# A change to a kernel

A Trainium2 kernel in raw Bass. Each change is traced through the code before it is run; then its result is given, and at the end why.

## The inputs

From the reference program:

~~~python
D_MODEL = 1024
BATCH = 1
SEQ = 256
DEPTH = 1
ATT_HEADS = 8
ATT_HEAD_DIM = 64
ATT_WIDTH = ATT_HEADS * ATT_HEAD_DIM
MOBA_BLOCK = 256
MOBA_TOPK = 3
MOBA_QBLOCK = 16
ROPE_THETA = 10000.0
HGRN_HEADS = 4
HGRN_KEY_DIM = 128
HGRN_VAL_DIM = 128
HGRN_FDIM = HGRN_HEADS * HGRN_KEY_DIM
HGRN_VDIM = HGRN_HEADS * HGRN_VAL_DIM
HGRN_CHUNK = 64
N_EXPERTS = 32
TOP_K = 4
D_EXPERT = 1024
SWIGLU_LIMIT = 7.0
SWIGLU_ALPHA = 1.702
MOE_BLOCK = 128
RMS_EPS = 1e-6
NEG = -1e30
IN_WIDTHS = [ATT_WIDTH, ATT_WIDTH, ATT_WIDTH,
             HGRN_FDIM, HGRN_FDIM, HGRN_VDIM, HGRN_VDIM,
             D_MODEL, D_MODEL]
D_IN = sum(IN_WIDTHS)
IN_SPLITS = list(np.cumsum(IN_WIDTHS)[:-1].tolist())
kernel_name = 'hybrid_moba_hgrn2_moe_block'
_drawn_inputs = setup_inputs
def setup_inputs(seed: int = 0) -> dict:
    key = jax.random.key(seed)
    ks = jax.random.split(key, 16)
    f32 = jnp.float32
    nrm = lambda k, shape, s: jax.random.normal(k, shape, f32) * s
    return {
        'x': jax.random.normal(ks[0], (BATCH, SEQ, D_MODEL), f32),
        'norm1_w': 1.0 + nrm(ks[1], (DEPTH, D_MODEL), 0.02),
        'w_in': nrm(ks[2], (DEPTH, D_MODEL, D_IN), D_MODEL ** -0.5),
        'moba_up': nrm(ks[3], (DEPTH, ATT_WIDTH, D_MODEL), ATT_WIDTH ** -0.5),
        'hgrn_lb_logits': nrm(ks[4], (DEPTH + 1, HGRN_FDIM), 0.1),
        'hgrn_norm_w': 1.0 + nrm(ks[5], (DEPTH, HGRN_VDIM), 0.02),
        'hgrn_up': nrm(ks[6], (DEPTH, HGRN_VDIM, D_MODEL), HGRN_VDIM ** -0.5),
        'w_out': nrm(ks[7], (DEPTH, D_MODEL, D_MODEL), D_MODEL ** -0.5),
        'norm2_w': 1.0 + nrm(ks[8], (DEPTH, D_MODEL), 0.02),
        'router_w': nrm(ks[9], (DEPTH, D_MODEL, N_EXPERTS), D_MODEL ** -0.5),
        'router_b': nrm(ks[10], (DEPTH, N_EXPERTS), 0.01),
        'w_gate_up': nrm(ks[11], (DEPTH, N_EXPERTS, D_MODEL, 2 * D_EXPERT), D_MODEL ** -0.5),
        'b_gate_up': nrm(ks[12], (DEPTH, N_EXPERTS, 2 * D_EXPERT), 0.01),
        'w_down': nrm(ks[13], (DEPTH, N_EXPERTS, D_EXPERT, D_MODEL), D_EXPERT ** -0.5),
        'b_down': nrm(ks[14], (DEPTH, N_EXPERTS, D_MODEL), 0.01),
        'final_norm_w': 1.0 + nrm(ks[15], (D_MODEL,), 0.02),
    }
def setup_inputs(seed=0):
    import zlib
    import numpy as np
    out = dict(_drawn_inputs(seed))
    spreads = {}
    factors = {'hgrn_lb_logits': 3.13,
     'hgrn_norm_w': 2.697,
     'b_gate_up': 8.0,
     'b_down': 8.0,
     'final_norm_w': 2.867}
    for name, (base, spread) in spreads.items():
        noise = np.random.default_rng([zlib.crc32(name.encode()), seed]).standard_normal(out[name].shape)
        drawn = base * np.exp(spread * noise) if base else spread * noise
        out[name] = __import__('jax').numpy.asarray(drawn.astype(out[name].dtype))
    for name, factor in factors.items():
        out[name] = (out[name] * factor).astype(out[name].dtype)
    return out
~~~

## The kernel

This version passes the check below. Parts that the changes do not touch are left out, as marked.

~~~python
import concourse.bass as bass
from concourse import mybir
from contextlib import ExitStack
F32 = mybir.dt.float32
F32R = mybir.dt.float32r
I32 = mybir.dt.int32
ALU = mybir.AluOpType
ACT = mybir.ActivationFunctionType
AX = mybir.AxisListType
P = 128
T = 256
TT = T // P
D = 1024
KD = D // P
HEADS, DH = 8, 64
GH, GK = 4, 128
CHUNK = 64
E = 32
# ... lines 19 to 27 left out
CYCLE = 5
SCALE = DH ** -0.5
# ... lines 30 to 38 left out
PIECES = [(FB, 1, "dve", ("C", 0), None), (QB, 0, "dve", ("C", 1), None), (QB, 1, "dve", ("B", 1), "f0")] + \
# ... lines 40 to 42 left out
    [(what, j, "dve", ("A", j % 2), "va1" if n < 2 else GATES[n - 2][0]) for n, (_, what, j) in enumerate(GATES)] + \
# ... lines 44 to 47 left out
AT_PIECE = {(p[0], p[1]): n for n, p in enumerate(PIECES)}
# ... lines 49 to 52 left out
def bank_units():
    u = [("rows", "dve")] + [(f"xT{tt}{j}", "act" if j else "dve") for tt in range(TT) for j in range(2)]
    u += [("f0", "act"), ("f1", "act"), ("q0", "dve"), ("q1", "dve")]
    u += [("qa0", "act"), ("D", "dve"), ("qa1", "act"), ("L6", "act"), ("X", "act")]
# ... lines 57 to 75 left out
AT_UNIT = {name: n for n, (name, _) in enumerate(UNITS)}
BANK_OF = [OWN_BANK.get(name, n % BANKS) for n, (name, _) in enumerate(UNITS)]
# ... lines 78 to 82 left out
class Steps:
    def __init__(self, eng, own):
        self.eng, self.own, self.count, self.last = eng, own, {}, None
    def did(self, ins, sem=None, by=1):
        sem = self.own if sem is None else sem
        key = sem.name
        self.count[key] = self.count.get(key, 0) + by
        ins.then_inc(sem, by)
        self.last = (sem, self.count[key])
    def settle(self):
        self.eng.wait_ge(*self.last)
def hybrid_block(nc, A, out):
    ctx = ExitStack()
    with ctx:
        def sb(name, shape, dt=F32):
            return ctx.enter_context(nc.sbuf_tensor(name, shape, dt))
        def sem(name):
            return ctx.enter_context(nc.semaphore(name))
# ... lines 101 to 124 left out
        XN = sb("XN", [P, TT, D])
        M = sb("M", [P, 13 * 1024])
        S = sb("S", [P, 8, 4096])
        X = sb("X", [P, TT, D])
# ... lines 129 to 132 left out
        SMALL = sb("SMALL", [P, 640])
# ... lines 134 to 140 left out
        SF = S[:].rearrange("p s n -> p (s n)")
        wr8 = [S[:, 8 - RING + s, :].rearrange("p (k n) -> p k n", k=KD) for s in range(RING)]
        wr4 = [S[:, 8 - RING + s, :].rearrange("p (k n) -> p k n", k=4) for s in range(RING)]
# ... lines 144 to 171 left out
        FW = mpage(6)
        SELT = sb("SELT", [P, T])
        hTe = mpage(0).rearrange("p (k s) -> p k s", k=KD)
        Y = mpage(1)
        gate, up = mpage(2)[:, 0:512], mpage(2)[:, 512:1024]
        sg, act = mpage(3)[:, 0:512], mpage(3)[:, 512:1024]
        actT = [mpage(4)[:, 512 * b:512 * b + 512].rearrange("p (c s) -> p c s", c=4) for b in range(2)]
        selT = SELT[:]
# ... lines 180 to 183 left out
        slots = [S[:, s, :] for s in range(8)] + [mpage(8, 4), EXTRA[:]]
# ... lines 185 to 189 left out
        ss, rstd, eps = SMALL[:, 0:2], SMALL[:, 2:4], SMALL[:, 4:5]
# ... lines 191 to 198 left out
        ssp = SMALL[:, 111:115].rearrange("p (t n) -> p t n", t=TT)
        ssb = SMALL[:, 115:117]
# ... lines 201 to 217 left out
        PS = [ctx.enter_context(nc.psum_tensor(f"PS{b}", [P, 512], F32)) for b in range(BANKS)]
        acc = [[PS[2 * t + n] for n in range(2)] for t in range(TT)]
        gu = [PS[4], PS[5]]
        gath, multi = PS[6], PS[7]
# ... lines 222 to 227 left out
        moe_small_loaded, bias_loaded, fw_loaded = sem("moe_small_loaded"), sem("bias_loaded"), sem("fw_loaded")
# ... lines 229 to 231 left out
        act_step, dve_step, pool_step = sem("act_step"), sem("dve_step"), sem("pool_step")
# ... lines 233 to 240 left out
        dx_ready, dx_exp, mix_step = sem("dx_ready"), sem("dx_exp"), sem("mix_step")
        round_moved, fin_step = sem("round_moved"), sem("fin_step")
        smax_ready, exp_ready, prob_ready = sem("smax_ready"), sem("exp_ready"), sem("prob_ready")
        osq_ready, rms_ready, sig_ready, yb_ready, mix_ready = (
            sem(n) for n in ("osq_ready", "rms_ready", "sig_ready", "yb_ready", "mix_ready"))
        root2_ready, rstd2_ready, xn2_ready = sem("root2_ready"), sem("rstd2_ready"), sem("xn2_ready")
# ... lines 247 to 254 stand in the diff
        hT_hi_ready, hT_lo_ready = sem("hT_hi_ready"), sem("hT_lo_ready")
        mix_hi_ready, mix_lo_ready = sem("mix_hi_ready"), sem("mix_lo_ready")
        ya_lo_ready, o_ready, o_hi_ready = sem("ya_lo_ready"), sem("o_ready"), sem("o_hi_ready")
        first_loaded, cst_loaded, router_loaded = sem("first_loaded"), sem("cst_loaded"), sem("router_loaded")
        slot_loaded = [sem(f"slot_loaded{s}") for s in range(SLOTS)]
        last_loaded = sem("last_loaded")
        weights_used = sem("weights_used")
        selw_ready = sem("selw_ready")
        sel_ready, selT_filled, selT_drained = sem("sel_ready"), sem("selT_filled"), sem("selT_drained")
        gath_filled, hTe_ready = sem("gath_filled"), sem("hTe_ready")
        gu_filled, gu_drained = sem("gu_filled"), sem("gu_drained")
        gate_ready, sigm_ready, act_ready = sem("gate_ready"), sem("sigm_ready"), sem("act_ready")
        up_ready = sem("up_ready")
        actT_filled, actT_ready = sem("actT_filled"), sem("actT_ready")
        y_filled, y_ready, moe_done = sem("y_filled"), sem("y_ready"), sem("moe_done")
# ... lines 270 to 284 left out
        wdn = A["w_down"].rearrange("l e (h p c) n -> (l e) h p (c n)", p=P, c=4)
        gu_slot = [w.rearrange("p (k n) -> p k n", k=2) for w in slots]
        dn_slot = [w.rearrange("p (k n) -> p k n", k=4) for w in slots]
# ... lines 288 to 290 left out
        def slot_src(e, m):
            src = wgu[e + m // 4, m % 4] if m < 8 else wdn[e + (m - 8) // 2, m % 2]
# ... lines 293 to 300 left out
        def _(sp):
            for tt in range(TT):
                sp.dma_start(X[:, tt, :], A["x"][0, tt * P:(tt + 1) * P, :]).then_inc(x_loaded[tt], 16)
            sp.dma_start(CST[:, 0:128], A["cst"][:, 0:128]).then_inc(ident_loaded, 16)
            def load(e, j, m):
                slot = ring(j, m)[0]
                sp.dma_start(slots[slot], slot_src(e, m)).then_inc(slot_loaded[slot], 16)
            for n, what in enumerate(LOADS):
                if what == GB1:
                    load(0, 0, 9)
                if what == "mu":
                    filled(sp, "kT1")
                    load(0, 0, 0)
                if what == "wo0":
                    filled(sp, "ya1")
                    load(0, 0, 1)
                if what == "wo1":
                    sp.wait_ge(yb_ready, 1)
                    load(0, 0, 3)
                if n >= RING:
                    filled(sp, last_unit[LOADS[n - RING]])
                s = n % RING
                dst = wr4[s] if what in ("mu", "hu") else wr8[s]
                if n == 0:
                    sp.dma_start(dst[:, :, 0:256], load_src[what][:, :, 0:256]).then_inc(first_loaded, 16)
                    sp.dma_start(dst[:, :, 256:512], load_src[what][:, :, 256:512]).then_inc(w_loaded[s], 16)
                else:
                    sp.dma_start(dst, load_src[what]).then_inc(w_loaded[s], 16)
                if n == 1:
                    sp.dma_start(CST[:, 128:], A["cst"][:, 128:]).then_inc(cst_loaded, 16)
                    sp.dma_start(MSK[:], A["lmask"].rearrange("p (m t) -> p m t", t=CHUNK)).then_inc(lmask_loaded, 16)
            filled(sp, "hu3")
            load(0, 0, 5)
            sp.wait_ge(mix_ready, 1)
            load(0, 0, 8)
            filled(sp, "wo10")
            for m in (2, 6):
                load(0, 0, m)
            filled(sp, "wo11")
            for m in (4, 7):
                load(0, 0, m)
            def used(p, m):
                if m >= 8 and m % 2:
                    sp.wait_ge(y_filled, p * 2 + (m - 8) // 2 + 1)
                elif m % 4 == 3:
                    sp.wait_ge(gu_filled, (p * 2 + m // 4) * 2 + 2)
                else:
                    sp.wait_ge(weights_used, p * 8 + (m - m // 4 if m < 8 else 6 + (m - 8) // 2) + 1)
# ... lines 349 to 355 left out
            with sp.Fori(0, 2) as c:
                for j in range(1, CYCLE + 1):
                    load_pair(c * CYCLE + j, c * (2 * CYCLE) + 2 * j, j)
            for j in range(1, CYCLE):
                load_pair(2 * CYCLE + j, 4 * CYCLE + 2 * j, j)
            last = E // 2 - 1
# ... lines 362 to 370 stand in the diff
                with sp.Fori(1, ROUNDS) as r:
                    with sp.If(most > r * CAP):
                        for m in range(12):
                            if m < SLOTS:
                                n = PER_ROUND[m] * SLOTS - SLOTS + m
                                used(r * (E // 2) + (n // 12 - E // 2), n % 12)
                            else:
                                used(r * (E // 2), m - SLOTS)
                            load(0, 0, m)
# ... lines 380 to 386 stand in the diff
            sp.wait_ge(out_stored, 16 * 2 * TT)
        @block.gpsimd
        def _(pool):
            st = Steps(pool, pool_step)
            st.did(nc.gpsimd.memset(reset, 1.0))
# ... lines 392 to 395 left out
            for raw, units, done in ((qraw, "qa", q_roped), (kraw, "ka", k_roped)):
                for tt in range(TT):
# ... lines 398 to 401 left out
                    cs = rcos[:, tt, :].unsqueeze(1).to_broadcast([P, HEADS, 32])
                    sn = rsin[:, tt, :].unsqueeze(1).to_broadcast([P, HEADS, 32])
                    st.settle()
                    for f in range(2):
                        nc.gpsimd.tensor_tensor(t1[:, :, f, :], r4[:, :, f, :], cs, ALU.mult)
# ... lines 407 to 410 left out
                    st.did(nc.gpsimd.tensor_tensor(r4[:, :, 1, :], t1[:, :, 1, :], t2[:, :, 1, :], ALU.add), done)
# ... lines 412 to 415 left out
        def _(se):
            st = Steps(se, act_step)
# ... lines 418 to 422 left out
            def root(dst, src, scale):
                return nc.scalar.activation(dst, src, ACT.Sqrt, bias=eps, scale=scale)
            se.wait_ge(eps_ready, 1)
            st.did(nc.scalar.activation(ssb[:, 0:1], eps, ACT.Sqrt))
            for tt in range(TT):
                se.wait_ge(x_loaded[tt], 16)
                st.did(nc.scalar.activation(XN[:, tt, :], X[:, tt, :], ACT.Square, accum_out=ss[:, tt:tt + 1]))
                st.settle()
                st.did(root(rroot[:, tt:tt + 1], ss[:, tt:tt + 1], 1.0 / D), root_ready)
# ... lines 432 to 444 left out
            for tt in range(TT):
                filled(se, f"xT{tt}1")
                for a in range(4):
                    ins = nc.scalar.activation(HT1[:, 4 + a, P * tt:P * tt + P], bank(f"xT{tt}1")[:, P * a:P * a + P],
                                               ACT.Copy, scale=n1w[:, 4 + a:5 + a])
# ... lines 450 to 468 left out
            def decays(n):
# ... lines 470 to 474 left out
                nc.scalar.activation(d4[:, :, 0, :], d4[:, :, 0, :], ACT.Exp, scale=-1.0)
# ... lines 476 to 514 left out
            def exps(h):
                se.wait_ge(smax_ready, h + 1)
                s = SM[:, h % 4, :]
                nc.scalar.activation(s[:, 0:128], s[:, 0:128], ACT.Exp, bias=nmx[:, 2 * h:2 * h + 1], scale=SCALE,
                                     accum_out=rsum[:, 2 * h:2 * h + 1])
                st.did(nc.scalar.activation(s[:, 128:384], s[:, 128:384], ACT.Exp, bias=nmx[:, 2 * h + 1:2 * h + 2],
                                            scale=SCALE, accum_out=rsum[:, 2 * h + 1:2 * h + 2]), exp_ready)
# ... lines 522 to 530 left out
            for j in range(2):
                filled(se, f"o{j}")
                nc.scalar.activation(sq[:, 512 * j:512 * j + 512], bank(f"o{j}")[:], ACT.Square).then_inc(osq_ready, 1)
# ... lines 534 to 588 left out
            def squares(tt, n):
                c = slice(512 * n, 512 * n + 512)
                wait_drained(se, f"wo{tt}{n}")
                st.did(nc.scalar.activation(XN[:, tt, c], X[:, tt, c], ACT.Square, accum_out=ssp[:, tt, n:n + 1]))
                st.settle()
                if n == 0:
                    st.did(nc.scalar.activation(ssb[:, tt:tt + 1], ssp[:, tt, 0:1], ACT.Identity, bias=eps, scale=1.0 / D))
                else:
                    st.did(nc.scalar.activation(rroot[:, tt:tt + 1], ssp[:, tt, 1:2], ACT.Sqrt,
                                                bias=ssb[:, tt:tt + 1], scale=1.0 / D), root2_ready)
# ... lines 599 to 610 left out
            se.dma_start(FW, A["final_norm_w"].unsqueeze(0).to_broadcast([P, D])).then_inc(fw_loaded, 16)
            se.wait_ge(lgmax_ready, 1)
            for tt in range(TT):
                st.did(nc.scalar.activation(cum[:, tt, :], lg[:, tt, :], ACT.Exp, bias=nm4[:, tt:tt + 1]), lgexp_ready)
            st.settle()
            nc.scalar.copy(nm4, nm4).then_inc(y_ready, 1)
            se.wait_ge(bias_ready, 1)
            se.dma_start(DN_B, A["b_down"][0]).then_inc(moe_small_loaded, 16)
            def expert(i, b):
                for half in range(2):
                    se.wait_ge(gate_ready, 2 * i + half + 1)
                    c = slice(256 * half, 256 * half + 256)
                    nc.scalar.activation(sg[:, c], gate[:, c], ACT.Sigmoid, scale=ALPHA).then_inc(sigm_ready, 1)
            def drain_y(i, b):
                se.wait_ge(y_filled, i + 1)
                rows = slice(64 * b, 64 * b + 64)
                nc.scalar.copy(Y[rows, 0:512], multi[0:64, :])
                nc.scalar.copy(Y[rows, 512:1024], multi[64:128, :]).then_inc(y_ready, 1)
            def pair(p, last=False):
                expert(p * 2, 0)
                se.wait_ge(selT_filled, p + 1)
                nc.scalar.copy(selT, gath[:, 0:T]).then_inc(selT_drained, 1)
# ... lines 633 to 639 stand in the diff
            se.wait_ge(rounds_ready, 1)
            most = se.value_load(CMI[0:1, 0:1], min_val=0, max_val=T)
            with se.Fori(0, E // 2 - 1) as p:
                pair(p)
            pair(E // 2 - 1, last=True)
            with se.If(most > CAP):
                with se.Fori(1, ROUNDS) as r:
                    with se.If(most > r * CAP):
                        with se.Fori(0, E // 2) as p:
                            pair(r * (E // 2) + p)
            nc.scalar.activation(ssb[:, 0:1], eps, ACT.Sqrt)
# ... lines 651 to 673 stand in the diff
            v = nc.vector
            def drain(name, ins):
                st.did(ins, drained_by["dve"])
            st.did(v.memset(eps, EPS), eps_ready)
            def unit_norm(tt):
                ve.wait_ge(root_ready, tt + 1)
                st.did(v.reciprocal(rstd[:, tt:tt + 1], rroot[:, tt:tt + 1]))
                st.settle()
                st.did(v.tensor_scalar(XN[:, tt, :], X[:, tt, :], rstd[:, tt:tt + 1], None, ALU.mult), xn_ready)
# ... lines 683 to 716 left out
            for h in range(GH):
                c = slice(T * h, T * h + T)
# ... lines 719 to 723 left out
            def silu(j):
                ve.wait_ge(sgq_ready, j + 1)
                c = slice(512 * j, 512 * j + 512)
# ... lines 727 to 786 left out
            st.did(v.tensor_scalar(SMALL[:, 608:609], eps, 1.0, None, ALU.mult), qk_ready)
# ... lines 788 to 795 left out
            take_level("D", DIAG)
# ... lines 797 to 840 left out
            for j in range(2):
                wait_drained(ve, f"ms{j}")
                c = slice(512 * j, 512 * j + 512)
                st.did(v.reciprocal(rms[:, c], rms[:, c]))
            ve.wait_ge(dve_step, st.count[dve_step.name])
            for h in range(GH):
                c = slice(T * h, T * h + T)
# ... lines 848 to 864 left out
            for j in range(4):
                c = slice(512 * j, 512 * j + 512)
# ... lines 867 to 873 left out
            for j in range(4):
                c = slice(512 * j, 512 * j + 512)
# ... lines 876 to 883 left out
            st.did(v.tensor_scalar(SMALL[:, 609:610], eps, 1.0, None, ALU.mult), mix_ready)
            def residual(tt, n):
# ... lines 886 to 893 left out
            def chosen(tt):
                ve.wait_ge(root2_ready, tt + 1)
                st.did(v.reciprocal(rstd[:, tt:tt + 1], rroot[:, tt:tt + 1]), rstd2_ready)
# ... lines 897 to 899 left out
                drain(f"lg{tt}", v.scalar_tensor_tensor(out=lt, in0=bank(f"lg{tt}")[:, 0:E], scalar=rstd[:, tt:tt + 1], in1=RB,
# ... lines 901 to 917 left out
            def first_places(tt):
# ... lines 919 to 923 left out
                for f in range(2):
                    ins = v.tensor_scalar(sel[:, tt, CAP * f:CAP * f + CAP], iota[:, 0:CAP], posm[:, tt, f:f + 1],
                                          rstd[:, tt:tt + 1], ALU.is_equal, ALU.mult)
# ... lines 927 to 933 left out
            residual(0, 0)
            residual(1, 0)
            residual(0, 1)
            turned_in(0)
            chosen(0)
            residual(1, 1)
# ... lines 940 to 944 left out
            def select(e):
                for tt in range(TT):
                    for f in range(2):
                        ins = v.tensor_scalar(sel[:, tt, CAP * f:CAP * f + CAP], iota[:, 0:CAP],
                                              posm[:, tt, bass.ds(e + f, 1)], rstd[:, tt:tt + 1],
# ... lines 950 to 961 left out
            def drain_gathered(p):
                for part, src in enumerate((gath, multi if isinstance(p, int) and p == 0 else gu[0])):
                    ve.wait_ge(gath_filled, p * 2 + part + 1)
                    v.tensor_tensor(hTe[:, 4 * part:4 * part + 4, :], src[:].rearrange("p (k s) -> p k s", k=4),
                                    n2w[:, 4 * part:4 * part + 4].unsqueeze(2).to_broadcast([P, 4, P]),
                                    ALU.mult).then_inc(hTe_ready, 1)
            def activate(i, half):
                c = slice(256 * half, 256 * half + 256)
                ve.wait_ge(gu_filled, i * 2 + half + 1)
                g2 = gu[half][:].rearrange("p (n f) -> p n f", f=2)
                v.tensor_scalar(gate[:, c], g2[:, :, 0], LIMIT, None, ALU.min).then_inc(gate_ready, 1)
                v.tensor_scalar(up[:, c], g2[:, :, 1], LIMIT, -LIMIT, ALU.min, ALU.max).then_inc(gu_drained, 1)
                ve.wait_ge(gu_drained, i * 2 + half + 3)
                v.scalar_tensor_tensor(out=up[:, c], in0=up[:, c], scalar=1.0, in1=gate[:, c],
                                       op0=ALU.add, op1=ALU.mult).then_inc(up_ready, 1)
                ve.wait_ge(up_ready, i * 2 + half + 1)
                ve.wait_ge(sigm_ready, i * 2 + half + 1)
                v.tensor_tensor(act.rearrange("p (c q) -> p q c", c=4)[:, 64 * half:64 * half + 64, :],
                                up[:, c].rearrange("p (q c) -> p q c", c=4), sg[:, c].rearrange("p (q c) -> p q c", c=4),
                                ALU.mult).then_inc(act_ready, 1)
            def drain_actT(i, b):
                ve.wait_ge(actT_filled, i + 1)
                v.tensor_copy(actT[b], (gu[1] if b else multi)[:].rearrange("p (c s) -> p c s", c=4)).then_inc(actT_ready, 1)
            def pair(p, e, last=False):
                activate(p * 2, 0)
                select_weighted(e)
                if not last:
                    select(e + 2)
                activate(p * 2, 1)
                drain_actT(p * 2, 0)
                activate(p * 2 + 1, 0)
                activate(p * 2 + 1, 1)
                drain_actT(p * 2 + 1, 1)
                if not last:
                    bias_selector(e + 2)
                    drain_gathered(p + 1)
            st.did(v.tensor_copy(SMALL[:, 611:612], eps), gu_drained)
            st.did(v.tensor_copy(SMALL[:, 612:613], eps), gu_drained)
# ... lines 1000 to 1016 left out
            filled(ve, "wT")
            drain("wT", v.tensor_copy(wT, bank("wT")[0:E, 0:T]))
            st.settle()
            most = ve.value_load(CMI[0:1, 0:1], min_val=0, max_val=T)
            with ve.Fori(0, E // 2 - 1) as p:
# ... lines 1022 to 1028 stand in the diff
                        v.tensor_scalar(posm, posm, -float(CAP), None, ALU.add).then_inc(round_moved, 1)
                        bias_selector(0)
                        ve.wait_ge(round_moved, r)
                        select(0)
                        drain_gathered(r * (E // 2))
                        with ve.Fori(0, E // 2 - 1) as p:
# ... lines 1035 to 1058 stand in the diff
            n_unit = [0]
            def claim(name):
                for user in BANK_USER[name]:
                    wait_drained(pe, user)
                return bank(name)
            def begin(name):
# ... lines 1065 to 1077 left out
            def transposed(name, tt, j):
                ps = begin(name)
                for a in range(4):
                    k = 4 * j + a
                    ins = tr(ps[:, P * a:P * a + P], XN[:, tt, P * k:P * k + P], ident)
# ... lines 1083 to 1091 left out
            for tt in range(TT):
                for j in range(2):
                    wait_drained(pe, f"xT{tt}{j}")
                for a in range(2):
                    for k in range(KD):
                        ins = mm(ps[:, T * a + P * tt:T * a + P * tt + P], w[:, k, P * a:P * a + P],
# ... lines 1098 to 1102 left out
            def split_T(name, what, j, hi=hT_hi, lo=hT_lo, lo_there=(hT_lo_ready, 1), kn=KD):
# ... lines 1104 to 1107 left out
                for a in range(2):
                    for w, x in ((w_h, hi), (w_l, hi), (w_h, lo)):
# ... lines 1110 to 1113 left out
                        for k in range(kn):
                            ins = mm(ps[:, T * a:T * a + T], w[:, k, P * a:P * a + P], x[:, k, :],
                                     start=(k == 0 and w is w_h and x is hi), stop=(k == kn - 1 and x is lo))
                end(ins)
            def split(name, what, tt, hi=hT_hi, lo=hT_lo, lo_there=(hT_lo_ready, 1)):
# ... lines 1119 to 1122 left out
                rows = slice(P * tt, P * tt + P)
                pe.wait_ge(hi_ready, n + 1)
                for k in range(KD):
                    mm(ps[:].rearrange("p (j n) -> p j n", j=2), hi[:, k, rows], w_h[:, k], start=(k == 0), stop=False)
                wait_lo(what, 1)
                for k in range(KD):
                    mm(ps[:], hi[:, k, rows], w_l[:, k, :], start=False, stop=False)
                pe.wait_ge(*lo_there)
                for k in range(KD):
                    ins = mm(ps[:].rearrange("p (j n) -> p j n", j=2), lo[:, k, rows], w_h[:, k], start=False,
# ... lines 1133 to 1137 left out
            def level(name):
                if name == "D":
# ... lines 1140 to 1150 left out
                for h in range(GH):
                    if name == "X":
                        ins = mm(ps[:, P * h:P * h + P], lhs[:, h, 0:P], rhs[:, h, P:T], start=True, stop=True)
                    elif name == "L6":
                        for b in range(2):
                            c = C * (GH * b + h)
                            ins = mm(ps[0:C, c:c + C], lhs[:, h, P * b:P * b + C],
                                     rhs[:, h, P * b + C:P * b + P], start=True, stop=True)
                    else:
                        for b in range(2):
                            for o in (0, C):
                                c = slice(P * b + o, P * b + o + C)
                                ins = mm(ps[o:o + C, C * (GH * b + h):C * (GH * b + h) + C], lhs[:, h, c], rhs[:, h, c],
# ... lines 1164 to 1173 left out
            def scores(h):
                both = begin(f"sc{h}"), bank(f"sc{h + 1}")
                claim(f"sc{h + 1}")
                for c, q, k in ((0, 0, 0), (128, 1, 1), (256, 1, 0)):
                    for f, ps in enumerate(both):
                        r = slice(64 * f, 64 * f + 64)
                        ins = mm(ps[:, c:c + P], qT[r, h // 2, P * q:P * q + P], kT[r, h // 2, P * k:P * k + P],
# ... lines 1181 to 1191 left out
            def recurrent_out(j):
                ps = begin(f"o{j}")
                for a in range(2):
                    h, o = 2 * j + a, T * a
                    c = slice(P * h, P * h + P)
                    for b in range(2):
                        ins = mm(ps[:, o + P * b:o + P * b + P], ib[:, b, c],
                                 AT[:, GH * b + h].rearrange("p f t -> p (f t)"), start=True, stop=(b == 0))
                    ins = mm(ps[:, o + P:o + T], ib[:, 0, c], CT[:, h, :], start=False, stop=True)
                end(ins)
            split("qa0", QA, 0)
            level("D")
# ... lines 1204 to 1238 left out
            for j in range(2):
                ps = begin(f"ms{j}")
                pe.wait_ge(osq_ready, j + 1)
                end(mm(ps[:], ones, sq[:, 512 * j:512 * j + 512], start=True, stop=True))
# ... lines 1243 to 1246 left out
            for j in range(2):
                ps = begin(f"ya{j}")
                for a in range(2):
                    for q, k, c in ((0, 0, 0), (1, 1, 128), (1, 0, 256)):
                        for f in range(2):
                            h = 4 * j + 2 * a + f
                            ins = mm(ps[64 * f:64 * f + 64, T * a + P * q:T * a + P * q + P],
# ... lines 1254 to 1262 left out
            def mixed():
# ... lines 1264 to 1267 left out
                def high(tt, ks):
                    for k in ks:
                        mm(ps[tt][:].rearrange("p (j n) -> p j n", j=2), mix_hi[:, k, P * tt:P * tt + P], w_h[:, k],
                           start=(k == 0), stop=False)
                def rest(tt, ks):
                    for k in ks:
                        mm(ps[tt][:], mix_hi[:, k, P * tt:P * tt + P], w_l[:, k, :], start=False, stop=False)
# ... lines 1275 to 1286 left out
                for tt in range(TT):
                    for k in range(KD):
                        ins = mm(ps[tt][:].rearrange("p (j n) -> p j n", j=2), mix_lo[:, k, P * tt:P * tt + P], w_h[:, k],
# ... lines 1290 to 1292 left out
            def keep_clock(n, free_bank):
                for _ in range(n):
                    mm(free_bank[:], ident, CST[:, 0:512], start=True, stop=True)
# ... lines 1296 to 1298 left out
            def high1(ps, tt):
                pe.wait_ge(hi_ready, n + 1)
                for k in range(KD):
                    mm(ps[:].rearrange("p (j n) -> p j n", j=2), mix_hi[:, k, P * tt:P * tt + P], w1_h[:, k],
                       start=(k == 0), stop=False)
            def rest1(ps, tt):
                wait_lo("wo1", 1)
                for k in range(KD):
                    mm(ps[:], mix_hi[:, k, P * tt:P * tt + P], w1_l[:, k, :], start=False, stop=False)
            def low1(ps, tt):
                for k in range(KD):
                    ins = mm(ps[:].rearrange("p (j n) -> p j n", j=2), mix_lo[:, k, P * tt:P * tt + P], w1_h[:, k],
                             start=False, stop=(k == KD - 1))
                end(ins, f"wo{tt}1")
            def turned_x1(tt, half):
                ps = claim(f"x1T{tt}{half}")
                wait_drained(pe, f"wo{tt}{half}")
                for a in range(4):
                    c = 512 * half + P * a
                    ins = tr(ps[:, P * a:P * a + P], X[:, tt, c:c + P], ident)
                end(ins, f"x1T{tt}{half}")
            def logits(tt, half):
                ps = claim(f"lg{tt}") if half == 0 else bank(f"lg{tt}")
                wait_drained(pe, f"x1T{tt}{half}")
                for k in range(4 * half, 4 * half + 4):
                    ins = mm(ps[:, 0:E], HT[:, k, P * tt:P * tt + P], RW[:, k, :], start=(k == 0), stop=(k == KD - 1))
                if half:
                    end(ins, f"lg{tt}")
            def places(tt):
                ps = claim(f"pos{tt}")
                pe.wait_ge(mask_ready, tt + 1)
                ins = mm(ps[:, 0:E], ucum, mask[:, tt, :], start=True, stop=(tt == 0))
                if tt:
                    ins = mm(ps[:, 0:E], ones, mask[:, 0, :], start=False, stop=True)
# ... lines 1333 to 1335 left out
            def first_gather(tt, part):
                for a in range(4):
                    ins = mm((multi if part else gath)[:, P * a:P * a + P], hidden(tt, 4 * part + a), sel[:, tt, :],
                             start=(tt == 0 and a == 0), stop=(tt == 1), skip_group_check=True)
# ... lines 1340 to 1366 left out
            for part in range(2):
                first_gather(1, part).then_inc(gath_filled, 1)
            def gather(p):
                pe.wait_ge(sel_ready, p + 1)
                for part, dst in enumerate((gath, gu[0])):
                    for a in range(4):
                        for tt in range(TT):
                            ins = mm(dst[:, P * a:P * a + P], hidden(tt, 4 * part + a), sel[:, tt, :],
                                     start=(tt == 0), stop=(tt == TT - 1))
                    ins.then_inc(gath_filled, 1)
            def totals():
                ps = bank("all")
                for tt in range(TT):
                    ins = mm(ps[:, 0:E], ones, mask[:, tt, :], start=(tt == 0), stop=(tt == TT - 1))
# ... lines 1381 to 1386 left out
            def combine():
                for tt in range(TT):
                    for n in range(2):
                        mm(acc[tt][n][:], selT[:, P * tt:P * tt + P], Y[:, 512 * n:512 * n + 512],
                           start=False, stop=True, skip_group_check=True)
            def arrived(at, m):
                r, c, j = at
                slot, before = ring(j, m)
                pe.wait_ge(slot_loaded[slot], r * (16 * PER_ROUND[slot]) + c * 96 + (before * 16 + 16))
                return slot
            def gate_up(at, i, m, b, opening):
                tok = slice(CAP * b, CAP * b + CAP)
                def one(half, k, slot, kk):
                    for g in range(2):
                        c = 1024 * g + 512 * half
                        ins = mm(gu[half][64 * g:64 * g + 64, :], hTe[:, k, tok], gu_slot[slot][:, kk, c:c + 512],
                                 start=(k == 0), stop=(k == KD - 1))
                    return ins
                for s in range(4):
                    if opening and m == 0 and s == 2:
                        pe.wait_ge(hTe_ready, 2)
                    slot = arrived(at, m + s)
                    if s < 3:
                        for kk in range(2):
                            for half in range(2):
                                if s == 0 and kk == 0:
                                    pe.wait_ge(gu_drained, i * 2 + half + 1)
                                ins = one(half, 2 * s + kk, slot, kk)
                        ins.then_inc(weights_used, 1)
                        if s == 2:
                            if opening:
                                pe.wait_ge(bias_ready, 1)
                            for half in range(2):
                                mm(gu[half][:], pick[:, b].rearrange("p g s -> p (g s)"),
                                   bias_parts[:, 512 * half:512 * half + 512], start=False, stop=False,
                                   skip_group_check=True)
                            if opening and m == 0:
                                totals()
                    else:
                        for half in range(2):
                            for kk in range(2):
                                ins = one(half, 6 + kk, slot, kk)
                            ins.then_inc(gu_filled, 1)
            def act_T(i, b):
                pe.wait_ge(act_ready, i * 2 + 2)
                if b:
                    pe.wait_ge(gu_drained, i * 2 + 4)
                else:
                    pe.wait_ge(y_ready, i + 1)
# ... lines 1436 to 1455 stand in the diff
                for tt in range(TT):
                    for n in range(2):
                        mm(acc[tt][n][:], wT[:, P * tt:P * tt + P], DN_B[:, 512 * n:512 * n + 512],
                           start=True, stop=True, skip_group_check=True)
            def add_residual():
                for tt in range(TT):
# ... lines 1462 to 1468 stand in the diff
                pe.wait_ge(hTe_ready, 1 if opening else p * 2 + 2)
                gate_up(at, i, 0, 0, opening)
                if not opening:
                    pe.wait_ge(y_ready, i + 1)
                    combine()
                else:
                    start_acc()
                pe.wait_ge(selw_ready, p + 1)
                for tt in range(TT):
                    ins = tr(gath[:, P * tt:P * tt + P], selw[:, tt, :], ident)
                ins.then_inc(selT_filled, 1)
                act_T(i, 0)
                if residual:
                    add_residual()
                gate_up(at, i + 1, 4, 1, False)
                down(at, i, 8, 0)
                act_T(i + 1, 1)
# ... lines 1486 to 1498 stand in the diff
                    pair(0, c, j)
            pair(0, 2, 1)
            pair(0, 2, 2, residual=True)
# ... lines 1502 to 1508 stand in the diff
                        gather(r * (E // 2))
                        pair(r, 0, 0, first=True)
                        with pe.Fori(0, 2) as c:
                            for j in range(1, CYCLE + 1):
                                pair(r, c, j)
# ... lines 1514 to 1526 stand in the diff
    import numpy as np
    c = np.zeros((P, 1152), np.float32)
    r = np.arange(P)
    c[:, 0:128] = np.eye(P)
    c[:, 128:256] = r[:, None] < r[None, :]
# ... lines 1532 to 1549 left out
def kernel(**inputs):
# ... lines 1551 to 1560 left out
    out = nc.dram_tensor("out_0_dram", (1, T, D), F32, kind="ExternalOutput").ap()
# ... lines 1562 to 1564 left out
~~~

## The check

Each version is built for the chip and then run in the instruction-level simulator with its race detector on. The run must end, and the outputs must be finite and agree with the reference within bounds. A version can fail by a data race, a semaphore race, a deadlock, NaN or inf, wrong values, a read of memory that it has not written, or a refusal by the build. The simulator fills memory that was never written with NaN and refuses most reads of bytes that still belong to an earlier tile.

## Change 1, to the kernel above

~~~diff
--- before.py
+++ after.py
@@ -247,8 +247,8 @@
         first_sel_ready = sem("first_sel_ready")
         lgmax_ready, lgexp_ready, mask_ready, wts_ready, rounds_ready = (
             sem(n) for n in ("lgmax_ready", "lgexp_ready", "mask_ready", "wts_ready", "rounds_ready"))
-        weighted, root3_ready, rstd_ready, out_ready, out_stored, last_y_ready = (
-            sem(n) for n in ("weighted", "root3_ready", "rstd_ready", "out_ready", "out_stored", "last_y_ready"))
+        root3_ready, rstd_ready, out_ready, out_stored, last_y_ready, left_y_filled = (
+            sem(n) for n in ("root3_ready", "rstd_ready", "out_ready", "out_stored", "last_y_ready", "left_y_filled"))
         squared = [sem(f"squared{n}") for n in range(2)]
         ident_loaded = sem("ident_loaded")
         hi_ready, lo_ready = sem("hi_ready"), {"dve": sem("lo_ready_dve"), "pool": sem("lo_ready_pool")}
@@ -362,9 +362,10 @@
             load_pair(last, E - 2, CYCLE, stop=11)
             used(last, 11 - SLOTS)
             last_slot = ring(CYCLE, 11)[0]
-            for part, done in ((0, slot_loaded[last_slot]), (1, last_loaded)):
-                sp.dma_start(S[:, last_slot, 2048 * part:2048 * part + 2048],
-                             wdn[E - 1, 1, :, 2048 * part:2048 * part + 2048]).then_inc(done, 16)
+            half = wdn[E - 1, 1].rearrange("p (c n) -> p c n", c=4)
+            for cs, left, done in ((slice(0, 4), 0, slot_loaded[last_slot]), (slice(0, 2), 512, last_loaded),
+                                   (slice(2, 4), 512, last_loaded)):
+                sp.dma_start(dn_slot[last_slot][:, cs, left:left + 512], half[:, cs, left:left + 512]).then_inc(done, 16)
             sp.wait_ge(rounds_ready, 1)
             most = sp.value_load(CMI[0:1, 0:1], min_val=0, max_val=T)
             with sp.If(most > CAP):
@@ -380,7 +381,7 @@
                         with sp.Fori(0, 3) as c:
                             for j in range(1, CYCLE + 1):
                                 load_pair(r * (E // 2) + c * CYCLE + j, c * (2 * CYCLE) + 2 * j, j)
-            for n, (tt, half) in enumerate(((0, 0), (0, 1), (1, 0))):
+            for n, (tt, half) in enumerate(((0, 1), (0, 0), (1, 1))):
                 c = slice(512 * half, 512 * half + 512)
                 sp.wait_ge(out_ready, n + 1)
                 sp.dma_start(out[0, tt * P:(tt + 1) * P, c], XN[:, tt, c]).then_inc(out_stored, 16)
@@ -633,7 +634,7 @@
                 expert(p * 2 + 1, 1)
                 drain_y(p * 2, 0)
                 if last:
-                    se.wait_ge(y_filled, p * 2 + 2)
+                    se.wait_ge(left_y_filled, 1)
                     nc.scalar.copy(Y[64:128, 0:512], multi[0:64, :]).then_inc(y_ready, 1)
                 else:
                     drain_y(p * 2 + 1, 1)
@@ -651,23 +652,22 @@
             done = st.count[act_step.name]
             for tt in range(TT):
                 se.wait_ge(moe_done, tt + 1)
-                for n in range(2):
-                    if n == 1:
-                        se.wait_ge(weighted, tt + 1)
-                    nc.scalar.activation(up, acc[tt][n][:], ACT.Square,
-                                         accum_out=ssp[:, tt, n:n + 1]).then_inc(squared[n], 1)
-                    se.wait_ge(squared[n], tt + 1)
-                    if n == 0:
-                        done += 1
-                        nc.scalar.activation(ssb[:, tt:tt + 1], ssp[:, tt, 0:1], ACT.Identity, bias=eps,
-                                             scale=1.0 / D).then_inc(act_step, 1)
-                se.wait_ge(act_step, done)
+                nc.scalar.activation(up, acc[tt][0][:], ACT.Square, accum_out=ssp[:, tt, 0:1]).then_inc(squared[0], 1)
+                se.wait_ge(squared[0], tt + 1)
+                done += 1
+                nc.scalar.activation(ssb[:, tt:tt + 1], ssp[:, tt, 0:1], ACT.Identity, bias=eps,
+                                     scale=1.0 / D).then_inc(act_step, 1)
+            se.wait_ge(act_step, done)
+            for tt in range(TT):
+                se.wait_ge(moe_done, TT + tt + 1)
+                nc.scalar.activation(up, acc[tt][1][:], ACT.Square, accum_out=ssp[:, tt, 1:2]).then_inc(squared[1], 1)
+                se.wait_ge(squared[1], tt + 1)
                 nc.scalar.activation(rroot[:, tt:tt + 1], ssp[:, tt, 1:2], ACT.Sqrt, bias=ssb[:, tt:tt + 1],
                                      scale=1.0 / D).then_inc(root3_ready, 1)
             se.wait_ge(rstd_ready, 2)
-            nc.scalar.activation(XN[:, 1, 512:1024], XN[:, 1, 512:1024], ACT.Copy, scale=rstd[:, 1:2]).then_inc(act_step, 1)
+            nc.scalar.activation(XN[:, 1, 0:512], XN[:, 1, 0:512], ACT.Copy, scale=rstd[:, 1:2]).then_inc(act_step, 1)
             se.wait_ge(act_step, done + 1)
-            se.dma_start(out[0, P:2 * P, 512:1024], XN[:, 1, 512:1024]).then_inc(out_stored, 16)
+            se.dma_start(out[0, P:2 * P, 0:512], XN[:, 1, 0:512]).then_inc(out_stored, 16)
         @block.vector
         def _(ve):
             st = Steps(ve, dve_step)
@@ -1022,7 +1022,7 @@
                 pair(p, p * 2)
             pair(E // 2 - 1, E - 2, last=True)
             ve.wait_ge(y_filled, E)
-            v.tensor_copy(Y[64:128, 512:1024], multi[64:128, :]).then_inc(last_y_ready, 1)
+            v.tensor_copy(Y[64:128, 512:1024], gath[64:128, :]).then_inc(last_y_ready, 1)
             with ve.If(most > CAP):
                 with ve.Fori(1, ROUNDS) as r:
                     with ve.If(most > r * CAP):
@@ -1035,24 +1035,18 @@
                             pair(r * (E // 2) + p, p * 2)
                         pair(r * (E // 2) + (E // 2 - 1), E - 2, last=True)
             f = Steps(ve, fin_step)
-            def weigh(tt, n):
-                ve.wait_ge(*((moe_done, tt + 1) if n else (squared[0], tt + 1)))
-                c = slice(512 * n, 512 * n + 512)
-                f.did(v.tensor_tensor(XN[:, tt, c], acc[tt][n][:], FW[:, c], ALU.mult), weighted if n else None)
-            def scale(tt, halves):
+            ve.wait_ge(fw_loaded, 16)
+            for tt in range(TT):
+                ve.wait_ge(squared[0], tt + 1)
+                f.did(v.tensor_tensor(XN[:, tt, 0:512], acc[tt][0][:], FW[:, 0:512], ALU.mult))
+            for tt in range(TT):
                 ve.wait_ge(root3_ready, tt + 1)
                 f.did(v.reciprocal(rstd[:, tt:tt + 1], rroot[:, tt:tt + 1]), rstd_ready)
                 f.settle()
-                for n in halves:
-                    c = slice(512 * n, 512 * n + 512)
-                    f.did(v.tensor_scalar(XN[:, tt, c], XN[:, tt, c], rstd[:, tt:tt + 1], None, ALU.mult), out_ready)
-            ve.wait_ge(fw_loaded, 16)
-            weigh(0, 1)
-            weigh(0, 0)
-            weigh(1, 1)
-            scale(0, (0, 1))
-            weigh(1, 0)
-            scale(1, (0,))
+                f.did(v.scalar_tensor_tensor(out=XN[:, tt, 512:1024], in0=acc[tt][1][:], scalar=rstd[:, tt:tt + 1],
+                                             in1=FW[:, 512:1024], op0=ALU.mult, op1=ALU.mult), out_ready)
+                if tt == 0:
+                    f.did(v.tensor_scalar(XN[:, 0, 0:512], XN[:, 0, 0:512], rstd[:, 0:1], None, ALU.mult), out_ready)
         @block.tensor
         def _(pe):
             mm, tr = nc.tensor.matmul, nc.tensor.transpose
@@ -1436,20 +1430,46 @@
                 for c in range(4):
                     ins = tr((gu[1] if b else multi)[:, P * c:P * c + P], act[:, P * c:P * c + P], ident)
                 ins.then_inc(actT_filled, 1)
-            def down(at, i, m, b, final=False):
+            def down(at, i, m, b):
                 pe.wait_ge(actT_ready, i + 1)
                 if b:
                     pe.wait_ge(y_ready, i + 1)
                 for kh in range(2):
                     slot = arrived(at, m + kh)
                     for k in range(4):
-                        if final and kh == 1 and k == 2:
-                            pe.wait_ge(last_loaded, 16)
                         for n in range(2):
                             ins = mm(multi[64 * n:64 * n + 64, :], actT[b][:, k, 64 * kh:64 * kh + 64],
                                      dn_slot[slot][:, k, 512 * n:512 * n + 512],
                                      start=(kh == 0 and k == 0), stop=(kh == 1 and k == 3))
                     ins.then_inc(y_filled if kh else weights_used, 1)
+            def combined(tt, n):
+                mm(acc[tt][n][:], selT[:, P * tt:P * tt + P], Y[:, 512 * n:512 * n + 512],
+                   start=False, stop=True, skip_group_check=True).then_inc(moe_done, 1)
+            def last_down(at, i, finish):
+                pe.wait_ge(actT_ready, i + 1)
+                pe.wait_ge(y_ready, i + 1)
+                def one(slot, kh, k, n):
+                    return mm((gath if n else multi)[64 * n:64 * n + 64, :], actT[1][:, k, 64 * kh:64 * kh + 64],
+                              dn_slot[slot][:, k, 512 * n:512 * n + 512], start=(kh == 0 and k == 0), stop=(kh == 1 and k == 3))
+                slot = arrived(at, 10)
+                for k in range(4):
+                    for n in range(2):
+                        ins = one(slot, 0, k, n)
+                ins.then_inc(weights_used, 1)
+                slot = arrived(at, 11)
+                for k in range(4):
+                    ins = one(slot, 1, k, 0)
+                ins.then_inc(left_y_filled, 1)
+                pe.wait_ge(last_loaded, 16)
+                for k in range(2):
+                    one(slot, 1, k, 1)
+                if finish:
+                    pe.wait_ge(y_ready, E + 1)
+                    combined(0, 0)
+                pe.wait_ge(last_loaded, 32)
+                for k in range(2, 4):
+                    ins = one(slot, 1, k, 1)
+                ins.then_inc(y_filled, 1)
             def start_acc():
                 wait_drained(pe, "wT")
                 pe.wait_ge(moe_small_loaded, 16)
@@ -1462,7 +1482,7 @@
                     for n in range(2):
                         mm(acc[tt][n][:], ident, X[:, tt, 512 * n:512 * n + 512], start=False, stop=True,
                            skip_group_check=True)
-            def pair(r, c, j, first=False, last=False, residual=False, final=False):
+            def pair(r, c, j, first=False, last=False, residual=False, final=False, finish=False):
                 at, p = (r, c, j), r * (E // 2) + c * CYCLE + j
                 i = p * 2
                 opening = first and isinstance(r, int)
@@ -1486,13 +1506,17 @@
                 pe.wait_ge(selT_drained, p + 1)
                 if not last:
                     gather(p + 1)
-                down(at, i + 1, 10, 1, final=final)
-            def last_pairs():
+                if final:
+                    last_down(at, i + 1, finish)
+                else:
+                    down(at, i + 1, 10, 1)
+            def last_pairs(finish):
                 for j in range(3, CYCLE):
                     pair(0, 2, j)
-                pair(0, 2, CYCLE, last=True, final=True)
-                pe.wait_ge(y_ready, E + 1)
-                pe.wait_ge(last_y_ready, 1)
+                pair(0, 2, CYCLE, last=True, final=True, finish=finish)
+                if not finish:
+                    pe.wait_ge(y_ready, E + 1)
+                    pe.wait_ge(last_y_ready, 1)
             pair(0, 0, 0, first=True)
             with pe.Fori(0, 2) as c:
                 for j in range(1, CYCLE + 1):
@@ -1502,7 +1526,7 @@
             pe.wait_ge(rounds_ready, 1)
             most = pe.value_load(CMI[0:1, 0:1], min_val=0, max_val=T)
             with pe.If(most > CAP):
-                last_pairs()
+                last_pairs(False)
                 with pe.Fori(1, ROUNDS) as r:
                     with pe.If(most > r * CAP):
                         pe.wait_ge(gu_drained, r * (2 * E) + 2)
@@ -1514,13 +1538,15 @@
                         for j in range(1, CYCLE + 1):
                             pair(r, 2, j, last=(j == CYCLE))
                         pe.wait_ge(y_ready, (r + 1) * E + 1)
+                for n in range(2):
+                    for tt in range(TT):
+                        combined(tt, n)
             with pe.Else():
-                last_pairs()
-            for tt in range(TT):
-                for n in range(2):
-                    ins = mm(acc[tt][n][:], selT[:, P * tt:P * tt + P], Y[:, 512 * n:512 * n + 512],
-                             start=False, stop=True, skip_group_check=True)
-                ins.then_inc(moe_done, 1)
+                last_pairs(True)
+                combined(1, 0)
+                pe.wait_ge(last_y_ready, 1)
+                for tt in range(TT):
+                    combined(tt, 1)
 _INS = ['x', 'norm1_w', 'w_in', 'moba_up', 'hgrn_lb_logits', 'hgrn_norm_w', 'hgrn_up', 'w_out', 'norm2_w', 'router_w',
         'router_b', 'w_gate_up', 'b_gate_up', 'w_down', 'b_down', 'final_norm_w']
 def shape_constants():
~~~

### Trace

1. The hunks, in order.
 - Semaphores: `weighted` goes and `left_y_filled` comes, so the total is unchanged.
 - SP last weight: two row-block DMAs become three. Columns 0:512 of all four blocks go to `slot_loaded[last_slot]`; columns 512:1024 of blocks 0:2 and of blocks 2:4 both go to `last_loaded`.
 - SP stores: the order becomes (0,1), (0,0), (1,1).
 - ACT `pair`: the last left drain waits `left_y_filled`.
 - ACT tail: left halves of both row tiles come first, right halves next, and the last scale and store move to XN[:,1,0:512].
 - DVE: the last Y copy reads `gath[64:128]`. The tail becomes two left weighings, then a fused `scalar_tensor_tensor` per right half.
 - PE: `last_down`, `combined`, the `finish` flag, and four `moe_done` increments instead of two.

2. DMA shapes. `wdn[E - 1, 1]` is [128, 4096]; split with c=4 it is [128, 4, 1024]. `dn_slot[...]` has the same layout, so `[:, cs, left:left + 512]` matches on both sides. The three pieces cover the slot once: 4x512, 2x512 and 2x512 columns. They follow `used(last, 11 - SLOTS)`, so the earlier slot contents have been consumed.

3. Does every reader wait for its piece? `arrived(at, 11)` covers the left columns, and the n=0 products for k=0..3 read only those. The n=1 products for k=0,1 follow `pe.wait_ge(last_loaded, 16)`, those for k=2,3 follow `pe.wait_ge(last_loaded, 32)`. The semaphore starts at 0. SP issues piece B (+16) and then piece C (+16), with no wait between them. Both can be in flight when PE waits for 16. Is 16 then proof that B landed? The Trainium skill's DMA page says a DMA's 16 is made of separate +1s from up to 16 engines, that completion is not FIFO per issuing engine, and that two DMAs in flight sharing one semaphore let a partial threshold be filled by the later one. For instance, 15 increments from B plus 1 from C give 16 with one engine's share of B still missing. The wait at 16 is therefore met by different sets of increments. The first n=1 matmul reads all 128 partitions of block 0, so its data is not ordered either. Only 32 is conclusive, and that wait comes after k=0,1.

4. Does anything else order B before that wait? `slot_loaded[last_slot]` belongs to piece A, which says nothing about B. `y_ready` and `actT_ready` come from ACT and DVE, which never observe B. The removed version gave `last_loaded` one DMA, so its 16 was that DMA's total. `out_stored` also has several DMAs in flight, but its only wait is the total, 64. Nothing printed closes this suspicion.

5. PSUM reuse in `last_down`. Could `gath` still hold the transposed selT? Before it stands `pe.wait_ge(selT_drained, p + 1)`, and a last pair performs no gather. The n=1 group opens with start on partitions 64:128 of PS6, the n=0 group on 0:64 of PS7. ACT reads multi[0:64] after `left_y_filled` reaches 1, while PE writes PS6 and PS0 only: no bank meeting. DVE reads gath[64:128] after `y_filled` reaches E. This closes.

6. Circular wait? With i=31, entry needs `y_ready` 32: the initial 1 plus 31 drains, the last being `drain_y(30, 0)`, which needs `y_filled` 31. PE then signals `left_y_filled`; ACT copies and raises `y_ready` to 33, which is E + 1. Only then does `combined(0, 0)` run. PE finishes n=1, raising `y_filled` to 32, and DVE raises `last_y_ready`. There is no cycle. `weights_used` still receives its one increment for m=10.

7. Y completeness. `combined(0,0)` and `combined(1,0)` read columns 0:512: rows 0:64 from the normal drain, rows 64:128 from the left copy, both covered by `y_ready` 33. DVE meanwhile writes columns 512:1024, which are disjoint. `combined(tt, 1)` follows `last_y_ready`. In the overflow branch `last_pairs(False)` waits for both, and the rounds end on `y_ready`.

8. Tail counts. Both branches issue (0,0), (1,0), (0,1), (1,1), so `moe_done` 1..4 agrees with ACT's `tt + 1` and `TT + tt + 1`. ACT's `done` rises by 2 and is waited before ssb is read; the final scale uses done+1. `squared[0]` and `squared[1]` separate successive writes of `up`. DVE's last reads of `up` precede `act_ready`, hence the last products and `moe_done` 1.

9. DVE tail. acc[tt][0] is read after `squared[0]`, and acc[tt][1] after `root3_ready`, which follows `squared[1]`: ACT and DVE do not share a bank at once. The fused instruction has one PSUM tensor, one SBUF tensor and a [P,1] scalar: legal. `settle()` orders the reciprocal before its use; on the strict FIFO Vector queue that completion also follows the weighings. Hence `rstd_ready` 2 also orders XN[:,1,0:512] for ACT. `out_ready` 1, 2, 3 mean (0,1), (0,0), (1,1), exactly SP's list. Four stores give 64. In the tail, XN is first overwritten after `moe_done` 1, behind the transposes that read it in PE order.

10. Weighing. The buffers, bank moves and tail counts close. The intermediate wait on `last_loaded` does not: it is ambiguous in both PE branches, on every run, because the two DMAs are issued back to back. The consequence is a semaphore race, with a data race on block 0 or 1 behind it; the ambiguous wait comes first. The forecast is that the detector reports the semaphore race. The remaining doubt is whether it treats same-queue DMA increments as ordered.

Verdict before the run: it fails with a semaphore race (chance of passing: 14 in 100).

### Result

The version failed with a semaphore race.

~~~text
SemaphoreRace: PE (I-9003) waits for semaphore $194 last_loaded >= 16, which can be met by SP (I-789) (incremented it to 16) and also by SP (I-790) (incremented it to 32): on hardware the wait may pass after either.
~~~

## Trying a fix

Step 3 found it: `last_loaded` >= 16 on PE (I-9003) can be met with increments of SP's I-789 or I-790, the pieces for blocks 0:2 and 2:4. Each piece needs its own semaphore; a wait on SP would serialize the transfers.

~~~diff
--- before.py
+++ after.py
@@ -258,5 +258,5 @@
         first_loaded, cst_loaded, router_loaded = sem("first_loaded"), sem("cst_loaded"), sem("router_loaded")
         slot_loaded = [sem(f"slot_loaded{s}") for s in range(SLOTS)]
-        last_loaded = sem("last_loaded")
+        last_loaded, tail_loaded = sem("last_loaded"), sem("tail_loaded")
         weights_used = sem("weights_used")
         selw_ready = sem("selw_ready")
@@ -365,5 +365,5 @@
             half = wdn[E - 1, 1].rearrange("p (c n) -> p c n", c=4)
             for cs, left, done in ((slice(0, 4), 0, slot_loaded[last_slot]), (slice(0, 2), 512, last_loaded),
-                                   (slice(2, 4), 512, last_loaded)):
+                                   (slice(2, 4), 512, tail_loaded)):
                 sp.dma_start(dn_slot[last_slot][:, cs, left:left + 512], half[:, cs, left:left + 512]).then_inc(done, 16)
             sp.wait_ge(rounds_ready, 1)
@@ -1467,5 +1467,5 @@
                     pe.wait_ge(y_ready, E + 1)
                     combined(0, 0)
-                pe.wait_ge(last_loaded, 32)
+                pe.wait_ge(tail_loaded, 16)
                 for k in range(2, 4):
                     ins = one(slot, 1, k, 1)
~~~

Each of the two semaphores now receives one DMA's 16, so each wait names one complete piece and both PE branches read only landed columns. The patch adds one semaphore; $194 for `last_loaded` suggests room below 256, but the full count is not printed. A second fault in the new PE, ACT or DVE tail could have been hidden, although its bank and count orderings recount cleanly. Passing is likely. Chance of passing: 87 in 100.

The patched version passed the check.

The run confirms that one semaphore per right-half piece is enough for this check, and that the added semaphore fits the build. The patched version was not run on a chip. The patch cures the fault: PE waits for the full 16 of each piece before reading it. It adds no wait and gives up neither the overlap of the pieces nor any part of the change, at the cost of one semaphore. Raising the first `last_loaded` wait to 32 would also be sound, but the products for k=0,1 would then wait for the piece that only k=2,3 read.

## Why change 1 failed

The deciding rule is on the Trainium skill's DMA page: a DMA's 16 is a sum of +1s from engines that finish independently, and two DMAs in flight on one semaphore can fill each other's threshold, so a wait below their total proves neither.

A chip would be at risk too: the page reports stale partitions on trn2 from this sharing. This kernel on a chip is not run. Before the change, the semaphore received only one DMA, so its 16 was that DMA's whole count.

The trace in hindsight. The forecast was right. Step 3 decided it, and step 4 found no other ordering of the first right-half piece.

Recounted: `y_ready` reaches 1 + 31 = 32 on entry to `last_down` and 33 = E + 1 after the left copy. `moe_done` goes 1 to 4, and `out_stored` ends at 4 x 16 = 64.

The result settles step 10's doubt: the checker does not treat the increments of these same-queue DMAs as ordered. The data race named behind the wait is absent from the patched version, since it waits for each piece's own 16. Its pass also supports steps 5 to 9, in the simulator only and for the branch that its inputs take. Step 2's claim about earlier slot contents leans in part on `load_pair` and `ring`, whose lines are left out.

To carry over. When several DMAs increment one semaphore, as after a split, check each wait below the total: while they can be in flight together, no count of that semaphore below their full sum proves that any given one has landed. A wait below the total is safe where the DMAs it does not count are ordered after the wait, or after the increments that it counts.
